# A change to a kernel

A Trainium2 kernel in raw Bass. Each change is traced through the code before it is run; then its result is given, and at the end why.

## The inputs

From the reference program:

~~~python
D_MODEL = 1024
BATCH = 1
SEQ = 256
DEPTH = 2
N_A_LAYERS = DEPTH // 2
N_B_LAYERS = DEPTH - N_A_LAYERS
HG_HEADS = 8
HG_DK = D_MODEL // HG_HEADS
HG_DV = D_MODEL // HG_HEADS
HG_KEY = HG_HEADS * HG_DK
HG_VAL = HG_HEADS * HG_DV
HG_CHUNK = 64
ATT_HEADS = 8
ATT_HD = D_MODEL // ATT_HEADS
ATT_SCALE = ATT_HD ** -0.5
MOBA_BLOCK = 256
MOBA_TOPK = 3
Q_CHUNK = 16
NUM_BUCKETS = 32
MAX_DISTANCE = 1024
N_GROUPS = 4
EXPERTS_PER_GROUP = 8
N_EXPERTS = N_GROUPS * EXPERTS_PER_GROUP
EXPERT_TOPK = 2
EXPERT_FF = D_MODEL // 2
ROW_BLOCK = 128
EPS = 1e-6
kernel_name = 'hgrn2_moba_yoco_hmoe'
_drawn_inputs = setup_inputs
def setup_inputs(seed: int = 0) -> dict:
    key = jax.random.key(seed)
    ks = jax.random.split(key, 24)
    def nrm(k, shape, scale):
        return jax.random.normal(k, shape, jnp.float32) * scale
    res = (2.0 * DEPTH) ** -0.5
    return {
        'x': nrm(ks[0], (BATCH, SEQ, D_MODEL), 1.0),
        'mix_norm': 1.0 + nrm(ks[1], (DEPTH, D_MODEL), 0.05),
        'ffn_norm': 1.0 + nrm(ks[2], (DEPTH, D_MODEL), 0.05),
        'hg_w_in': nrm(ks[3], (N_A_LAYERS, D_MODEL, 2 * HG_KEY + 2 * HG_VAL), D_MODEL ** -0.5),
        'hg_lb': nrm(ks[4], (N_A_LAYERS + 1, HG_KEY), 0.5),
        'hg_o_norm': 1.0 + nrm(ks[5], (N_A_LAYERS, HG_DV), 0.05),
        'hg_w_out': nrm(ks[6], (N_A_LAYERS, HG_VAL, D_MODEL), HG_VAL ** -0.5 * res),
        'kv_norm': 1.0 + nrm(ks[7], (D_MODEL,), 0.05),
        'w_kv': nrm(ks[8], (D_MODEL, 2 * ATT_HEADS * ATT_HD), D_MODEL ** -0.5),
        'k_norm': 1.0 + nrm(ks[9], (ATT_HD,), 0.05),
        'att_w_q': nrm(ks[10], (N_B_LAYERS, D_MODEL, ATT_HEADS * ATT_HD), D_MODEL ** -0.5),
        'q_norm': 1.0 + nrm(ks[11], (N_B_LAYERS, ATT_HD), 0.05),
        'att_w_o': nrm(ks[12], (N_B_LAYERS, ATT_HEADS * ATT_HD, D_MODEL), (ATT_HEADS * ATT_HD) ** -0.5 * res),
        'rel_bias': nrm(ks[13], (NUM_BUCKETS, ATT_HEADS), 0.5),
        'moe_w_group': nrm(ks[14], (DEPTH, D_MODEL, N_GROUPS), D_MODEL ** -0.5),
        'moe_b_group': nrm(ks[15], (DEPTH, N_GROUPS), 0.01),
        'moe_w_expert': nrm(ks[16], (DEPTH, D_MODEL, N_EXPERTS), D_MODEL ** -0.5),
        'moe_b_expert': nrm(ks[17], (DEPTH, N_EXPERTS), 0.01),
        'moe_w_in': nrm(ks[18], (DEPTH, N_EXPERTS, D_MODEL, 2 * EXPERT_FF), D_MODEL ** -0.5),
        'moe_w_out': nrm(ks[19], (DEPTH, N_EXPERTS, EXPERT_FF, D_MODEL), EXPERT_FF ** -0.5 * res),
    }
def setup_inputs(seed=0):
    import zlib
    import numpy as np
    out = dict(_drawn_inputs(seed))
    spreads = {}
    factors = {'kv_norm': 4.582,
     'k_norm': 8.0,
     'q_norm': 5.829,
     'moe_b_group': 6.703,
     'moe_b_expert': 5.332}
    for name, (base, spread) in spreads.items():
        noise = np.random.default_rng([zlib.crc32(name.encode()), seed]).standard_normal(out[name].shape)
        drawn = base * np.exp(spread * noise) if base else spread * noise
        out[name] = __import__('jax').numpy.asarray(drawn.astype(out[name].dtype))
    for name, factor in factors.items():
        out[name] = (out[name] * factor).astype(out[name].dtype)
    return out
~~~

## The kernel

This version passes the check below. Parts that the changes do not touch are left out, as marked.

~~~python
import concourse.bass as bass
from concourse import mybir
from contextlib import ExitStack
FP32 = mybir.dt.float32
I32 = mybir.dt.int32
U8 = mybir.dt.uint8
ALU = mybir.AluOpType
ACT = mybir.ActivationFunctionType
AX = mybir.AxisListType
P = 128
T = 256
TT = T // P
D = 1024
KD = D // P
H = 8
# ... lines 16 to 21 left out
QSCALE = float(P) ** -0.5
# ... lines 23 to 26 left out
QUADS = E // GRP
QC = 3 * GRP
EXTRAS = 3
RING = 8
EXTRA_HOME = {RING: 0, RING + 1: 1, 0: 2}
UN = 2
ITERS = QUADS // UN
TURNS = QC * UN // RING
MAXPASS = T // CAP
MIX0, MOE0 = 0, 10
MIX1 = MOE0 + QC * QUADS - EXTRAS
# ... lines 38 to 44 stand in the diff
LATE = SMALL + 204 + 2 * KD * (NG + E) + P
(POW_MIX0, _, POW_O, _, _, _, POW_FFN0, _, POW_MIX1, _, POW_K, POW_Q, POW_FFN1, _) = range(1, 15)
def build(nc, x, hg_w_in, hg_w_out, w_kv, att_w_q, att_w_o, rel_bias, moe_w_in, moe_w_out, c_turned, c_rows, c_first, c_late, c_masks, c_bucket, c_future, out):
    with ExitStack() as ctx:
        def sb(name, shape, dt=FP32):
            return ctx.enter_context(nc.sbuf_tensor(name, shape, dt))
        def sem(name):
            return ctx.enter_context(nc.semaphore(name))
        ctx.enter_context(nc.allow_non_contiguous_dma(reason="small vectors spread over partitions"))
        ps = ctx.enter_context(nc.psum_tensor("ps", [P, 8, 512], FP32))
        bias_dram = nc.dram_tensor("bias_scratch", (H, P * (NR + 1)), FP32, kind="Internal").ap()
        ring = sb("ring", [P, RING, 4096])
        xs = sb("xs", [P, TT, D])
        first = sb("first", [P, FIRST])
        late = sb("late", [P, LATE])
        ident = first[:, 0:P]
        before = late[:, 0:P]
# ... lines 62 to 65 left out
        wcol = first[:, P:P + 5 * KD].rearrange("p (w k) -> p w k", k=KD)
        wrow = first[:, P + 5 * KD:P + 7 * KD].rearrange("p (l k) -> p l k", k=KD)
        lbl = first[:, P + 7 * KD:FIRST].rearrange("p (a h) -> p a h", h=H)
        lbw = sb("lbw", [P, 6, H])
# ... lines 70 to 75 left out
        rstd = sb("rstd", [P, 18])
        mhalf = sb("mhalf", [P, 18])
        nmax = sb("nmax", [P, H, 2])
        esum = sb("esum", [P, H, 2])
        einv = sb("einv", [P, H, 2])
# ... lines 81 to 84 left out
        def region(i, k=1):
            return work[:, i:i + k, :].rearrange("p r n -> p (r n)")
# ... lines 87 to 94 left out
        v_all = region(6).rearrange("p (a n) -> p a n", n=D)
        gate = region(7).rearrange("p (a n) -> p a n", n=D)
        xn = region(5).rearrange("p (a n) -> p a n", n=D)
        xT = region(5).rearrange("p (k t) -> p k t", t=T)
        squares = region(7).rearrange("p (a n) -> p a n", n=D)
        scale_row = region(7)[:, 0:T]
        scale_diag = region(7)[:, T:2 * T].rearrange("p (a t) -> p a t", t=P)
        osq = region(0).rearrange("p (a n) -> p a n", n=D)
        og = region(1).rearrange("p (a n) -> p a n", n=D)
        oT = region(5).rearrange("p (k t) -> p k t", t=T)
        hkvT = hT
        hqT = region(1).rearrange("p (k t) -> p k t", t=T)
        kn = region(2).rearrange("p (a n) -> p a n", n=D)
        qn = region(3).rearrange("p (a n) -> p a n", n=D)
# ... lines 109 to 114 stand in the diff
        x_out = region(6).rearrange("p (a n) -> p a n", n=D)
        hrT = region(2)[:, 0:1024].rearrange("p (k t) -> p k t", t=P)
        xgT = region(2).rearrange("p (b k s) -> p b k s", b=2, s=P)
        y = region(1)[:, 0:1024]
        en = region(1)[:, 1024:1536]
# ... lines 120 to 144 left out
        future = region(6)[0:H, 1430:1430 + NR]
        brow = region(6)[0:H, 0:NR]
# ... lines 147 to 153 left out
        key_part_in = sem("first_key_rows_in")
# ... lines 155 to 158 left out
        ms_ready, rstd_ready, eps_added = sem("ms_ready"), sem("rstd_ready"), sem("ffn_eps_added")
# ... lines 160 to 166 left out
        hT_dve, hT_act = sem("hT_by_dve"), sem("hT_by_act")
# ... lines 168 to 186 left out
        st_done, s_ready = sem("spread_transposed"), sem("spread_ready")
        down_done, y_ready, c_done = sem("down_done"), sem("y_ready"), sem("combine_done")
        kq_done, sq_done, kqn_ready, tkq_done, kqT_ready = (sem(n) for n in ("kq_done", "kq_squares", "kq_normed",
                                                                             "kq_transposed", "kqT_ready"))
        av_done, av_ready = sem("att_v_done"), sem("att_v_ready")
# ... lines 192 to 197 stand in the diff
                                                "silu", "hid", "ht", "hidT", "y", "ye", "c", "x", "back",
                                                "end")}
              for l in range(2)]
        def chunk(c):
            return ring[:, c % RING, :]
# ... lines 203 to 210 left out
        def home(layer, r, it):
            return extra[EXTRA_HOME[r]] if in_extra(r, it) else chunk(ring_chunk(layer, r, it))
# ... lines 213 to 216 left out
        def up_view(c):
            return chunk(c).rearrange("p (k n) -> p k n", n=512)
        def down_view(c):
            return c.rearrange("p (k n) -> p k n", n=D)
        def rows_view(c):
            return c.rearrange("p (k n) -> p k n", n=2 * FF)
        def rows_of(w, half):
            return w[half * 512:(half + 1) * 512, :].rearrange("(p k) n -> p k n", k=KD // 2)
        def down_rows(w):
            return w.rearrange("(p k) n -> p k n", k=KF)
        def tile_half(lhs, a, j):
# ... lines 228 to 233 stand in the diff
                body(it)
            further_passes()
            body(ITERS - 1)
        def is_int(v, n):
            return type(v) is int and v == n
        block = ctx.enter_context(nc.Block())
        @block.sync
        def _(sp):
            sp.dma_start(first[:], c_first).then_inc(first_in, 16)
            sp.dma_start(xs[:, 0, :], x[0, 0:P, :]).then_inc(x_in[0], 16)
            sp.dma_start(xs[:, 1, :], c_turned).then_inc(x_in[1], 16)
            def expert_read(layer, r, it=0):
                q = layer * QUADS + r // QC
                if r % QC < GRP:
                    return rows_done, it * UN + (q + 1)
                if r % QC < 2 * GRP:
                    return up_done, it * (2 * UN) + (2 * q + 2)
# ... lines 251 to 257 stand in the diff
                return ((f_done, 2), (f_done, 4), (q_done, 2), (q_done, 4), (vg_done, 3), (vg_done, 4), (vg_done, 6),
                        (vg_done, 8), (pr_done, 6), (pr_done, 7))[c]
            def load(c, dst, src):
                if c >= RING:
                    sp.wait_ge(*read(c - RING))
                sp.dma_start(dst, src).then_inc(loaded[c % RING], 16)
            def load_expert(layer, r, dst, src, it):
                c = ring_chunk(layer, r, it)
                if in_extra(r, it):
# ... lines 267 to 271 left out
                    else:
                        sp.wait_ge(pv_done, 4)
                        sp.wait_ge(mx_ready, H)
                    sp.dma_start(dst, src).then_inc(extra_in[EXTRA_HOME[r]], 16)
                    return
                if is_int(it, 0) and c < MOE[layer] + RING:
                    if c - RING in (MIX0 + 8, MIX1 + 6):
                        sp.wait_ge(sums_ready, OUT_SUMS[layer] + 7)
# ... lines 280 to 284 left out
                sp.dma_start(dst, src).then_inc(loaded[c % RING], 16)
# ... lines 286 to 290 left out
            for i, ks in enumerate((slice(0, 2), slice(2, 4), slice(4, KD))):
                sp.dma_start(up_view(MIX0)[:, ks, :], f_cols[:, ks, :])\
# ... lines 293 to 299 left out
            for c, j in enumerate((0, 1, 6, 4, 7, 5)):
# ... lines 301 to 304 left out
            for j in range(2):
                load(MIX0 + 8 + j, rows_view(chunk(MIX0 + 8 + j)), row_half(hg_w_out[0], j))
            def expert_chunk(layer, j, e, copy, c):
                if j < 2:
                    copy(rows_view(c), rows_of(moe_w_in[layer, e], j))
                else:
                    copy(down_view(c), down_rows(moe_w_out[layer, e]))
            def experts(layer):
                def load_freed(r0):
                    for part, ks in ((0, slice(0, 1)), (1, slice(1, KD // 2))):
# ... lines 315 to 318 left out
                        for r in range(r0, r0 + GRP - 1):
                            c = ring_chunk(layer, r, 0)
                            def copy(dst, src):
                                sp.dma_start(dst[:, ks, :], src[:, ks, :])\
                                  .then_inc(loaded[c % RING] if part else first_part_in, 16)
# ... lines 324 to 342 left out
                def load_last_up(it):
                    r = QC * UN - 2 * GRP
                    for part in range(2):
                        ks = slice(part * (KD // 4), (part + 1) * (KD // 4))
                        for x in range(GRP):
# ... lines 348 to 350 left out
                            sp.dma_start(rows_view(chunk(c))[:, ks, :], rows_of(moe_w_in[layer, E - GRP + x], 1)[:, ks, :])\
                              .then_inc(loaded[c % RING] if part else up_part_in, 16)
# ... lines 353 to 364 left out
            def over(layer):
# ... lines 366 to 368 left out
                with sp.If(n > 1):
                    sp.wait_ge(down_done, 2 * ((layer + 1) * QUADS - UN))
                    with sp.Fori(1, n) as b:
                        with sp.Fori(0, QUADS) as q:
                            v = b * QUADS + q - (QUADS - 1)
                            sp.wait_ge(s["x"], v)
                            for j in range(2 * GRP):
                                expert_chunk(layer, j // GRP, q * GRP + j % GRP,
                                             lambda dst, src: sp.dma_start(dst, src).then_inc(s["w"], 16), chunk(j))
                            sp.wait_ge(s["up"], v)
                            for j in range(GRP):
                                expert_chunk(layer, 2, q * GRP + j,
                                             lambda dst, src: sp.dma_start(dst, src).then_inc(s["wd"], 16), chunk(j))
# ... lines 382 to 384 left out
            for i, w in enumerate((w_kv[:, 0:D], att_w_q[0], w_kv[:, D:2 * D], att_w_o[0])):
                half_of = rows_of if i < 3 else row_half
                for j in range(2):
                    if c == MIX1:
                        sp.wait_ge(*read(c - RING))
                        for ks in (slice(0, 2), slice(2, 4)):
                            sp.dma_start(rows_view(chunk(c))[:, ks, :], half_of(w, j)[:, ks, :])\
                              .then_inc(loaded[c % RING] if ks.start else key_part_in, 16)
# ... lines 393 to 403 left out
        def _(pool):
# ... lines 405 to 408 left out
            def root(i, c0, c1):
                pool.wait_ge(ms_ready, i)
                pool.tensor_tensor(rstd[:, c0:c1], ms[:, c0:c1], mhalf[:, c0:c1], ALU.pow).then_inc(rstd_ready, 1)
            def ffn_roots(i):
                for a in range(TT):
                    pool.wait_ge(ms_ready, i + a)
                    pool.tensor_scalar(ms[:, a:a + 1], ms[:, a:a + 1], EPS, None, ALU.add).then_inc(eps_added, 1)
                    eps_steps[0] += 1
                    pool.wait_ge(eps_added, eps_steps[0])
                    pool.tensor_tensor(rstd[:, a:a + 1], ms[:, a:a + 1], mhalf[:, a:a + 1], ALU.pow).then_inc(rstd_ready, 1)
# ... lines 419 to 424 left out
            pool.dma_start(bias_dram.rearrange("h (p n) -> h p n", p=P)[:, :, 0:NR],
                           brow.unsqueeze(1).to_broadcast([H, P, NR])).then_inc(biasout, 16)
# ... lines 427 to 432 left out
            pool.wait_ge(kq_done, 2)
            pool.dma_start(bias, bass.AP(bias_dram.tensor, P - 1, [[NR, P], [P * (NR + 1), H], [1, T]])).then_inc(biasload, 16)
# ... lines 435 to 438 left out
        def _(act):
            def transposed(n, a, bank, dsts):
                act.wait_ge(nt_done, n)
                ts = slice(a * P, (a + 1) * P)
                for dst, w in dsts:
# ... lines 444 to 446 left out
                    i.then_inc(hT_act, 1)
# ... lines 448 to 451 left out
            act.activation(squares[:, 1, :], xs[:, 1, :], ACT.Square, accum_out=ms[:, 1:2]).then_inc(x_squared, 1)
            act.wait_ge(lb_in, 1)
            act.activation(lbw[:, 2:4, :], lbw[:, 0:2, :], ACT.Exp).then_inc(lb_exp, 1)
            for hp in range(4):
                part = f_all[:, hp * 512:(hp + 1) * 512]
# ... lines 457 to 460 left out
                act.activation(part, part if hp < 2 else ps[:, heads_bank(0, hp), :], ACT.Exp, scale=-1.0).then_inc(f_exp, 1)
            for hp in range(4):
                act.wait_ge(q_done, hp + 1)
                act.activation(qp_all[:, hp * 512:(hp + 1) * 512], ps[:, heads_bank(1, hp), :], ACT.Copy,
                               scale=QSCALE).then_inc(q_ready, 1)
            def pack_sources(l):
                m = 1 << l >> 1
                act.wait_ge(upd_ready, l)
                for a in range(TT):
                    part = ks_all.rearrange("p (h a n two m) -> p h a n two m", h=H, a=TT, two=2, m=m)[:, :, a, :, a, :]
                    i = act.copy(sources.rearrange("p h (n two m) -> p h n two m", two=2, m=m)[:, :, :, a, :], part)
                i.then_inc(sources_ready, 1)
            for l, (kind, i) in enumerate(VG):
# ... lines 474 to 477 left out
                if kind:
                    act.activation(gate[:, i % 2, half], ps[:, 4 + l % 4, :], ACT.Exp, scale=-1.0).then_inc(g_exp, 1)
                else:
                    if i == 0:
                        act.wait_ge(biasout, 16)
                    act.copy(v_all[:, i % 2, half], ps[:, 4 + l % 4, :]).then_inc(v_ready, 1)
            act.wait_ge(lev_done, 9)
            act.wait_ge(upd_ready, 8)
            act.copy(scross, ps[:, 0:2, :].rearrange("p b (h t) -> p (b h) t", t=P)).then_inc(cross_ready, 1)
            for g in range(4):
                act.wait_ge(o_done, g + 1)
                act.activation(osq[:, g // 2, (g % 2) * 512:(g % 2 + 1) * 512], ps[:, 4 + g, :],
                               ACT.Square).then_inc(osq_done, 1)
# ... lines 491 to 495 left out
            def hold_first_product(layer):
                act.wait_ge(pr_done, 7 * layer + 1)
                act.copy(first_product, ps[:, 4, :].rearrange("p (q k) -> p k q", k=4)).then_inc(oT_ready, 1)
# ... lines 499 to 501 left out
            def weighted_columns(layer, buf, half, bank):
                for k in range(4):
                    i = act.activation(xgT[:, buf, 4 * half + k, :], ps[:, bank, k * P:(k + 1) * P], ACT.Copy,
                                       scale=wrow[:, layer, 4 * half + k:4 * half + k + 1])
                return i
            def over(layer):
# ... lines 508 to 510 left out
                with act.If(n > 1):
                    with act.Fori(1, n) as b:
                        with act.Fori(0, QUADS) as q:
# ... lines 514 to 518 left out
                            act.copy(spread, ps[:, 4, 0:T]).then_inc(s["sp"], 1)
                            act.wait_ge(s["up"], v)
                            act.activation(en, ps[:, 6, :], ACT.Exp, scale=-1.0).then_inc(s["exp"], 1)
                            act.wait_ge(s["y"], v)
                            act.copy(y, ps[:, 6:8, :].rearrange("p b n -> p (b n)")).then_inc(s["ye"], 1)
                    act.wait_ge(s["end"], 1)
            def moe(layer):
                def router_columns(a):
                    act.wait_ge(nt_done, 2 * ((2, 6)[layer] + a) + 2 - a)
                    act.copy(hrT[:, 4:8, :], ps[:, 2 * a + 1, :].rearrange("p (k t) -> p k t", t=P)).then_inc(hT_act, 1)
                for a in range(TT):
# ... lines 530 to 532 left out
                    act.activation(ps[:, 2 + 2 * a:4 + 2 * a, :].rearrange("p b n -> p (b n)"), xs[:, a, :], ACT.Square, scale=D ** -0.5,
# ... lines 534 to 546 left out
                def body(it):
                    for u in range(UN):
                        q = P0 + u
                        first = is_int(it, 0) and u == 0
                        if not last_quad(it, u) and not first:
# ... lines 552 to 555 left out
                        act.activation(en, ps[:, 6, :], ACT.Exp, scale=-1.0).then_inc(exp_done, 1)
                        if first:
                            gathered(it, u + 1)
                        for half in range(2):
                            act.wait_ge(down_done, it * (2 * UN) + (2 * q + 1 + half))
                            if not (type(it) is int and it * UN + q < 1):
                                act.wait_ge(c_done, it * (4 * UN) + 4 * q)
                            act.copy(y[:, half * 512:(half + 1) * 512], ps[:, 6 + half, :]).then_inc(y_ready, 1)
                act.wait_ge(gat_done, 2 * P0 + 2)
                weighted_columns(layer, 0, 1, 1).then_inc(xg_ready, 2)
                over_quads(act, body, lambda: over(layer))
            moe(0)
# ... lines 568 to 581 stand in the diff
                    act.activation(dst[:, 2 * b:2 * b + 2, :], ps[:, i0 + b, :].rearrange("p (k t) -> p k t", t=T),
                                   ACT.Copy, scale=kqcol[:, w:w + 1]).then_inc(kqT_ready, 1)
            def att_v(i):
                act.wait_ge(av_done, i + 1)
                act.activation(v_all[:, i % 2, (i // 2) * 512:(i // 2 + 1) * 512], ps[:, i, :], ACT.Copy,
                               scale=rstd[:, XR + i % 2:XR + i % 2 + 1]).then_inc(av_ready, 1)
# ... lines 588 to 593 left out
            def prob_T(h):
                act.wait_ge(pt_done, h + 1)
                act.copy(probT[:, h, :], ps[:, 4 + h % 4, 0:NR]).then_inc(pT_ready, 1)
            def heads_o(b):
                act.wait_ge(pv_done, b + 1)
                act.copy(oT[:, 2 * b:2 * b + 2, :], ps[:, b, :].rearrange("p (k t) -> p k t", t=T))\
# ... lines 600 to 606 left out
            for h in range(4, H):
# ... lines 608 to 620 left out
        def _(dve):
            steps = [0]
            def link(ins):
                steps[0] += 1
                ins.then_inc(dv, 1)
                dve.wait_ge(dv, steps[0])
            def mean_ready(c0, c1, width):
                dve.tensor_scalar(ms[:, c0:c1], ms[:, c0:c1], 1.0 / width, EPS, ALU.mult, ALU.add)\
                   .then_inc(ms_ready, 1)
            def rms(i, c0, c1, width, meanwhile=lambda: None):
                mean_ready(c0, c1, width)
                meanwhile()
                dve.wait_ge(rstd_ready, i)
            def transposed(n, a, bank, dsts):
                dve.wait_ge(nt_done, 2 * n + 1)
                ts = slice(a * P, (a + 1) * P)
                for dst, w in dsts:
                    src = ps[:, bank, :].rearrange("p (k t) -> p k t", t=P)
                    dve.tensor_tensor(dst[:, 0:4, ts], src, wcol[:, w, 0:4].unsqueeze(2).to_broadcast([P, 4, P]),
                                      ALU.mult).then_inc(hT_dve, 1)
            def loaded_in(c):
                dve.wait_ge(loaded[c % RING], 16 * (c // RING + 1))
            def column_difference(c, n):
                loaded_in(c)
                dve.tensor_tensor(quarter(c, 0, 1), quarter(c, 0, 1), quarter(c, 0, 0), ALU.subtract).then_inc(sums_ready, 1)
# ... lines 646 to 651 stand in the diff
                partial = A[1][0]
                n = OUT_SUMS[layer]
                def add(a, half, bank, op=ALU.add):
                    dst = x_rows[:, a, 4 * half:4 * half + 4, :]
                    return dve.tensor_tensor(dst, dst, in_rows(ps[:, bank, :]), op)
                def add_partial(a, half):
                    dst = x_rows[:, a, 4 * half:4 * half + 4, :]
                    return dve.tensor_tensor(dst, dst, partial, ALU.add)
# ... lines 660 to 663 left out
                dve.tensor_tensor(out_diff, A[0][0], A[1][0], ALU.subtract)
                dve.tensor_tensor(A[1][0], A[1][0], A[1][1], ALU.add).then_inc(sums_ready, 1)
                dve.wait_ge(sums_ready, n + 2)
                dve.wait_ge(pr_done, 7 * layer + 1)
                dve.tensor_tensor(A[0][0], A[1][0], A[0][0], ALU.subtract).then_inc(sums_ready, 1)
                dve.wait_ge(oT_ready, 5 * layer + 5)
                added(add(0, 0, 4), 1)
                dve.wait_ge(sums_ready, n + 3)
                dve.wait_ge(pr_done, 7 * layer + 2)
                dve.tensor_tensor(A[0][1], A[0][1], A[0][0], ALU.subtract).then_inc(sums_ready, 1)
                added(add(0, 0, 5), 2)
                dve.wait_ge(pr_done, 7 * layer + 3)
                dve.tensor_tensor(B[0][1], B[1][1], B[0][1], ALU.subtract).then_inc(sums_ready, 1)
                dve.wait_ge(sums_ready, n + 5)
                dve.tensor_tensor(B[0][0], B[0][1], B[0][0], ALU.subtract).then_inc(sums_ready, 1)
                link(add(0, 1, 6))
                link(add(1, 1, 6))
                dve.wait_ge(pr_done, 7 * layer + 4)
                link(add(0, 1, 7))
                dve.wait_ge(pr_done, 7 * layer + 5)
                link(dve.tensor_tensor(partial, first_product, in_rows(ps[:, 4, :]), ALU.add))
                added(add_partial(0, 1), 3)
                dve.tensor_tensor(B[1][0], B[0][1], B[1][0], ALU.subtract).then_inc(sums_ready, 1)
                yield
                dve.wait_ge(pr_done, 7 * layer + 6)
                link(dve.tensor_tensor(partial, partial, in_rows(ps[:, 5, :]), ALU.add))
# ... lines 690 to 693 left out
                added(add(1, 0, 7, ALU.subtract), 5)
                yield
            def projected_and_routed(layer, c, lhs):
                def router_columns(a):
                    dve.wait_ge(nt_done, 2 * ((2, 6)[layer] + a) + a + 1)
                    dve.tensor_copy(hrT[:, 0:4, :], ps[:, 2 * a, :].rearrange("p (k t) -> p k t", t=P)).then_inc(hT_dve, 1)
                if layer == 0:
                    dve.wait_ge(x_natural, 16)
                sums = projection_sums(layer, c, lhs)
# ... lines 703 to 711 left out
            def routed(layer, a):
                dve.wait_ge(rt_done, 2 * layer + a + 1)
                dve.wait_ge(rstd_ready, (POW_FFN0, POW_FFN1)[layer] + a)
# ... lines 715 to 768 left out
            for a in range(TT):
                dve.wait_ge(rstd_ready, POW_MIX0 + a)
                dve.tensor_scalar(scale_diag[:, a, :], ident, rstd[:, a:a + 1], None, ALU.mult).then_inc(diag_ready, 1)
# ... lines 772 to 774 left out
            dve.wait_ge(hT_act, 2)
            dve.wait_ge(hT_dve, 2)
            dve.tensor_tensor(hT, xT, scale_row.unsqueeze(1).to_broadcast([P, KD, T]), ALU.mult).then_inc(row_ready, 1)
            link(dve.tensor_tensor(lbw[:, 4, :], lbl[:, 0, :], lbl[:, 1, :], ALU.max))
            dve.tensor_tensor(lbw[:, 0:2, :], lbl, lbw[:, 4:5, :].to_broadcast([P, 2, H]),
                              ALU.subtract).then_inc(lb_in, 1)
# ... lines 781 to 785 left out
            for hp in range(4):
                sl = slice(hp * 512, (hp + 1) * 512)
                if hp < 2:
                    dve.wait_ge(f_done, hp + 1)
                    dve.tensor_tensor(f_all[:, sl].rearrange("p (h t) -> p h t", t=T), ps[:, 2 * hp:2 * hp + 2, 0:T],
                                      scale_row.unsqueeze(1).to_broadcast([P, 2, T]), ALU.mult).then_inc(f_scaled, 1)
# ... lines 792 to 799 left out
                dve.tensor_scalar(ks_all[:, sl], f_all[:, sl], -1.0, 1.0, ALU.mult, ALU.add).then_inc(k_ready, 1)
                if hp == 1:
                    dve.wait_ge(rb_in, 16 * 3)
                    dve.wait_ge(rb_done, 1)
                    dve.tensor_tensor(brow, ps[0:H, 7, 0:NR], future, ALU.add).then_inc(rb_ready, 1)
            def level(l):
# ... lines 806 to 809 left out
                else:
# ... lines 811 to 813 left out
                    def scaled(v, a, block):
                        part = v.rearrange("p (h a n two m) -> p h a n two m", h=H, a=TT, two=2, m=m)[:, :, a, :, block, :]
# ... lines 816 to 824 left out
                if l == 0:
                    scored = ps[:, 0:4, :].rearrange("p b (h t) -> p (b h) t", t=P)
                    dve.copy_predicated(sdiag, masks[:, 0:1, :].to_broadcast([P, 2 * H, P]), scored).then_inc(pred_done, 1)
# ... lines 828 to 864 left out
            for a in range(TT):
                o_squares(2 * a)
                o_squares(2 * a + 1)
                for g in (2 * a, 2 * a + 1):
                    dve.wait_ge(rstd_ready, POW_O + g)
# ... lines 870 to 876 left out
            def passes(layer):
# ... lines 878 to 883 left out
                dve.tensor_scalar(nblk[:, layer:layer + 1], nblf[:, 0:1], 1.0, None, ALU.add).then_inc(nblk_ready, 1)
            def over(layer):
# ... lines 886 to 888 left out
                with dve.If(n > 1):
                    dve.tensor_scalar(shifted, pos, 0.0, None, ALU.add).then_inc(s["shift"], 1)
                    dve.wait_ge(s["shift"], 1)
                    dve.memset(mark[:, 2:3], 0.0).then_inc(s["x"], 1)
                    with dve.Fori(1, n) as b:
                        dve.tensor_scalar(shifted, shifted, -float(CAP), None, ALU.add).then_inc(s["shift"], 1)
                        dve.wait_ge(s["shift"], b + 1)
                        dve.memset(mark[:, 4:5], 0.0)
                        with dve.Fori(0, QUADS) as q:
# ... lines 898 to 905 left out
                            dve.tensor_scalar(en, en, 1.0, None, ALU.add).then_inc(s["silu"], 1)
# ... lines 907 to 930 left out
            def moe(layer):
                P0 = layer * QUADS
                def silu(it, u):
                    q = P0 + u
                    dve.wait_ge(exp_done, it * UN + (q + 1))
                    dve.tensor_scalar(en, en, 1.0, None, ALU.add).then_inc(den_ready, 1)
# ... lines 937 to 965 left out
                def weigh(it, u):
# ... lines 967 to 970 left out
                    dve.tensor_tensor(pickw, pick, wgt[:, it * UN + u].unsqueeze(3).to_broadcast([P, TT, GRP, BLK]),
# ... lines 972 to 983 left out
            def add_experts(layer, half):
                for a in range(TT):
                    dve.wait_ge(c_done, 4 * (layer + 1) * QUADS - 3 + 2 * half + a)
                    dst = x_rows[:, a, 4 * half:4 * half + 4, :]
                    if layer == 0:
                        dve.tensor_tensor(dst, dst, in_rows(ps[:, 2 * a + half, :]), ALU.add).then_inc(moe_added, 1)
                    else:
                        dve.tensor_tensor(x_out[:, a, half * 512:(half + 1) * 512].rearrange("p (q k) -> p q k", k=4),
                                          dst.rearrange("p k q -> p q k"),
                                          ps[:, 2 * a + half, :].rearrange("p (q k) -> p q k", k=4), ALU.add)\
                           .then_inc(moe_added, 1)
            def first_columns(dst, w):
                for a in range(TT):
                    dve.wait_ge(nt_done, 8 + a + 1)
                    dve.tensor_tensor(dst[:, 0:4, a * P:(a + 1) * P], ps[:, 4 + 2 * a, :].rearrange("p (k t) -> p k t", t=P),
                                      wcol[:, w, 0:4].unsqueeze(2).to_broadcast([P, 4, P]), ALU.mult).then_inc(hT_dve, 1)
            moe(0)
# ... lines 1001 to 1006 stand in the diff
                                              scalar=0.0, op0=ALU.mult, op1=ALU.add,
                                              accum_out=ms[:, XR + b:XR + b + 1]))
# ... lines 1009 to 1020 stand in the diff
                    j = dve.tensor_scalar(rstd[:, a * H:(a + 1) * H], rstd[:, a * H:(a + 1) * H],
# ... lines 1022 to 1034 stand in the diff
                    bank = 4 + h % 4
                    dve.wait_ge(sc_done, h + 1)
                    dve.tensor_tensor(prob[:, h, 0:P], ps[:, bank, 0:P], bias[:, h, P:T], ALU.add)
                    link(dve.tensor_tensor(prob[:, h, P:NR], ps[:, bank, P:NR], bias[:, h, :], ALU.add))
                    dve.tensor_reduce(nmax[:, h, 0:1], prob[:, h, 0:P], AX.X, ALU.max, negate=True)
                    dve.tensor_reduce(nmax[:, h, 1:2], prob[:, h, P:NR], AX.X, ALU.max, negate=True)\
# ... lines 1041 to 1047 left out
            projected_and_routed(1, MIX1 + 6, oT)
# ... lines 1049 to 1052 left out
        def _(pe):
            def mm(o, l, r, start=True, stop=True):
                return pe.matmul(o, l, r, start=start, stop=stop)
            def tr(o, i):
                return pe.transpose(o, i, ident)
            def arrived(c, it=0):
                pe.wait_ge(loaded[c % RING], it * (16 * TURNS) + 16 * (c // RING + 1))
            def transposes(n, a, bank, src, half_in=lambda half: None):
                for k in range(KD):
                    if k % 4 == 0:
                        half_in(k // 4)
                    i = tr(ps[:, bank + k // 4, (k % 4) * P:(k % 4 + 1) * P], src[:, a, k * P:(k + 1) * P])
                    if k % 4 == 3:
                        i.then_inc(nt_done, 1)
            def project(c, lhs, bank, a, signal):
                arrived(c)
                for k in range(KD):
                    i = mm(ps[:, bank, :], lhs[:, k, a * P:(a + 1) * P], up_view(c)[:, k, :], k == 0, k == KD - 1)
                i.then_inc(signal, 1)
            def project_rows(c, j, lhs, bank, a, half):
                arrived(c)
                for k in range(KD // 2):
                    i = mm(ps[:, bank, :], lhs[:, j * (KD // 2) + k, a * P:(a + 1) * P],
                           rows_view(chunk(c))[:, k, half * 512:(half + 1) * 512],
                           j == 0 and k == 0, j == 1 and k == KD // 2 - 1)
                return i
            def product(bank, left, right, ks=range(4)):
                for k in ks:
                    i = mm(ps[:, bank, :], left[:, k, :], right[:, k, :], k == 0, k == 3)
                return i
            def keep_busy(n, bank):
                for i in range(n):
                    mm(ps[:, bank, 384:512], ones[:], ones[:])
# ... lines 1086 to 1091 left out
            for k in range(KD):
                if k == 0:
                    pe.wait_ge(hT_dve, 2)
                if k == KD // 2:
                    pe.wait_ge(hT_act, 2)
                    pe.wait_ge(diag_ready, 2)
                    mm(ps[:, 7, 0:T], ones[:], scale_diag.rearrange("p a t -> p (a t)")).then_inc(row_done, 1)
# ... lines 1099 to 1109 left out
            mm(ps[0:H, 7, 0:NR], rbw, bucket).then_inc(rb_done, 1)
# ... lines 1111 to 1166 left out
            def out_and_router(layer, n, c, lhs):
# ... lines 1168 to 1186 left out
                product(4, A[0][0], B[0][0]).then_inc(pr_done, 1)
# ... lines 1188 to 1191 left out
                product(5, A[0][1], B[1][0]).then_inc(pr_done, 1)
                pe.wait_ge(sums_ready, s + 2)
                product(6, A[1][0], B[0][1]).then_inc(pr_done, 1)
                pe.wait_ge(sums_ready, s + 4)
                product(7, A[0][1], B[1][1]).then_inc(pr_done, 1)
                pe.wait_ge(sums_ready, s + 5)
                pe.wait_ge(x_added, x + 1)
                pe.wait_ge(oT_ready, 5 * layer + 5)
                product(4, A[0][0], B[0][1]).then_inc(pr_done, 1)
                pe.wait_ge(x_added, x + 2)
                row_columns(0, 0)
                pe.wait_ge(sums_ready, s + 6)
                product(5, out_diff, B[0][0]).then_inc(pr_done, 1)
                pe.wait_ge(x_added, x + 3)
                row_columns(0, 1)
                pe.wait_ge(sums_ready, s + 7)
                product(7, A[1][1], B[1][0], range(1))
                router(layer, 0)
                product(7, A[1][1], B[1][0], range(1, 4)).then_inc(pr_done, 1)
# ... lines 1211 to 1214 left out
                mm(ps[:, 6, 0:E], before, asg[:, 0, :]).then_inc(pos_done, 1)
# ... lines 1216 to 1219 left out
            def router(layer, a):
                ks = list(range(4, 8)) + list(range(4)) if a else range(KD)
                for n, k in enumerate(ks):
                    if k == 0:
                        pe.wait_ge(hT_dve, (3, 9)[layer] + a)
                    if k == KD // 2:
                        pe.wait_ge(hT_act, (3, 9)[layer] + a)
# ... lines 1227 to 1295 left out
            def moe(layer, meanwhile=lambda a: None):
# ... lines 1297 to 1323 left out
                mm(ps[:, 7, 0:E], before, asg[:, 1, :], False, True).then_inc(pos_done, 1)
# ... lines 1325 to 1336 left out
                def body(it):
                    for u in range(UN):
# ... lines 1339 to 1353 left out
                        first = is_int(it, 0) and u == 0
                        if first:
# ... lines 1356 to 1366 left out
                            mm(ps[:, 0, 0:E], ones[:], asg[:, 1, :], False, True).then_inc(count_done, 1)
# ... lines 1368 to 1373 left out
                        if not last and not first:
# ... lines 1375 to 1382 left out
                        if first:
# ... lines 1384 to 1386 left out
                        if first:
# ... lines 1388 to 1400 left out
                        if not last:
# ... lines 1402 to 1404 left out
                            for half in range(2):
                                for a in range(TT):
                                    combine(it, u, a, half, first, False)
# ... lines 1408 to 1418 left out
                        for a in range(TT):
                            meanwhile(a)
                            combine(it, u, a, 1, False, True)
                over_quads(pe, body, lambda: over(layer))
            def columns_T(half, a):
                pe.wait_ge(moe_added, 2 * half + a + 1)
                for k in range(4 * half, 4 * half + 4):
# ... lines 1426 to 1455 stand in the diff
                    if a == 0:
                        pe.wait_ge(kqn_ready, n0 + 2)
                    for h in range(H):
                        i = tr(ps[:, bank0 + h // 2, (h % 2) * T + a * P:(h % 2) * T + (a + 1) * P],
                               src[:, a, h * P:(h + 1) * P])
                        if a and h % 2:
                            i.then_inc(tkq_done, 1)
            def att_v(part):
                j, half = part // 2, part % 2
                if j == 0:
                    pe.wait_ge(kqT_ready, 2 * half + 2)
                for a in range(TT):
                    i = project_rows(MIX1 + 4 + j, j, hkvT, 2 * half + a, a, half)
                    if j:
                        i.then_inc(av_done, 1)
            def scores(h):
                if h >= 4:
                    pe.wait_ge(mx_ready, h - 3)
                bank = 4 + h % 4
                mm(ps[:, bank, 0:P], qT[:, h, 0:P], kT[:, h, 0:P])
                mm(ps[:, bank, P:NR], qT[:, h, P:T], kT[:, h, :]).then_inc(sc_done, 1)
# ... lines 1477 to 1485 left out
            def probs_v(b):
                pe.wait_ge(pT_ready, 2 * b + 2)
                for h in (2 * b, 2 * b + 1):
                    o = (h % 2) * T
                    mm(ps[:, b, o:o + T], v_all[:, 0, h * P:(h + 1) * P], probT[:, h, 0:T], True, False)
                    i = mm(ps[:, b, o + P:o + T], v_all[:, 1, h * P:(h + 1) * P], probT[:, h, T:NR], False, True)
                i.then_inc(pv_done, 1)
            heads_transposes(kn, 0, 0)
            att_v(0)
            heads_transposes(qn, 4, 2)
# ... lines 1496 to 1500 left out
            for h in range(4, H):
# ... lines 1502 to 1511 left out
            out_and_router(1, 6, MIX1 + 6, oT)
            moe(1)
_INS = ['x', 'hg_w_in', 'hg_w_out', 'w_kv', 'att_w_q', 'att_w_o', 'rel_bias', 'moe_w_in', 'moe_w_out']
def constants(v):
# ... lines 1516 to 1539 left out
    first = np.concatenate(
# ... lines 1541 to 1550 left out
    first, late = (np.ascontiguousarray(a, dtype=np.float32) for a in (first, late))
# ... lines 1552 to 1577 left out
~~~

## The check

Each version is built for the chip and then run in the instruction-level simulator with its race detector on. The run must end, and the outputs must be finite and agree with the reference within bounds. A version can fail by a data race, a semaphore race, a deadlock, NaN or inf, wrong values, a read of memory that it has not written, or a refusal by the build. The simulator fills memory that was never written with NaN and refuses most reads of bytes that still belong to an earlier tile.

## Change 1, to the kernel above

~~~diff
--- before.py
+++ after.py
@@ -38,7 +38,8 @@
 MOE1 = MIX1 + 8
 MOE = [MOE0, MOE1]
 NR = 3 * P
-OUT_SUMS = (0, 7)
+KQ_SUMS, KQ_COPIED = (7, 14), (0, 3)
+OUT_SUMS = (0, 21)
 XR = 16
 FIRST = P + 7 * KD + 2 * H
 SMALL = P + BLK + E
@@ -109,6 +110,8 @@
         kT = region(4).rearrange("p (h t) -> p h t", t=T)
         qT = region(5).rearrange("p (h t) -> p h t", t=T)
         bias = region(7).rearrange("p (h s) -> p h s", s=T)
+        kq_rows = (kn, qn)
+        kq_squares = region(6).rearrange("p (a n) -> p a n", n=D)
         prob = region(2, 2)[:, 0:H * NR].rearrange("p (h s) -> p h s", s=NR)
         probT = region(0, 2)[:, 0:H * NR].rearrange("p (h s) -> p h s", s=NR)
         x_rows = xs[:].rearrange("p a (k q) -> p a k q", k=KD)
@@ -192,6 +195,7 @@
         sc_done, mx_ready, ex_done, pn_ready = (sem(n) for n in ("scores_done", "max_ready", "probs_exp",
                                                                  "probs_ready"))
         pt_done, pT_ready, pv_done = sem("probs_transposed"), sem("probT_ready"), sem("pv_done")
+        copied, kq_final = sem("products_copied"), sem("kq_rows_final")
         sums_ready = sem("quarter_sums_ready")
         out_done = sem("out_done")
         ov = [{n: sem(f"over{l}_{n}") for n in ("w", "wd", "shift", "picked", "pick", "gat", "xg", "st", "sp", "up", "exp",
@@ -228,6 +232,8 @@
             return lhs[:, 4 * j:4 * j + 4, a * P:(a + 1) * P]
         def quarter(c, j, half):
             return rows_view(chunk(c + j))[:, :, half * 512:(half + 1) * 512]
+        def four_sums(i):
+            return region(i).rearrange("p (s k t) -> p s k t", s=4, t=P)
         def over_quads(eng, body, further_passes):
             body(0)
             with eng.Fori(1, ITERS - 1) as it:
@@ -251,7 +257,7 @@
                 return down_done, it * (2 * UN) + (2 * q + 2)
             def read(c):
                 if c >= MIX1:
-                    return ((kq_done, 1), (kq_done, 4), (kq_done, 5), (kq_done, 8), (av_done, 1), (av_done, 4),
+                    return ((kq_done, 7), (kq_done, 7), (kq_done, 14), (kq_done, 14), (av_done, 1), (av_done, 4),
                             (pr_done, 13), (pr_done, 14))[c - MIX1]
                 if c >= MOE0:
                     return expert_read(0, c - MOE0 + EXTRAS)
@@ -568,14 +574,24 @@
             for dst, w in ((hkvT, 1), (hqT, 2)):
                 for a in range(TT):
                     transposed(8 + 2 + a + 1, a, 4 + 2 * a, [(dst, w)])
-            for i in range(8):
-                dst = (kn, qn)[i // 4]
-                half, a = (i % 4) // 2, i % 2
-                act.wait_ge(kq_done, i + 1)
-                if i < TT:
-                    act.wait_ge(rstd_ready, POW_MIX1 + a)
-                act.activation(dst[:, a, half * 512:(half + 1) * 512], ps[:, (i // 4) * 4 + 2 * a + half, :],
-                               ACT.Square, scale=rstd[:, XR + a:XR + a + 1]).then_inc(sq_done, 1)
+            def rows_and_squares(m):
+                dst = kq_rows[m]
+                act.wait_ge(kq_done, 7 * m + 1)
+                act.copy(dst[:, 1, 0:512], ps[:, 4 * m, :]).then_inc(copied, 1)
+                act.wait_ge(kq_done, 7 * m + 3)
+                for a in range(TT):
+                    act.copy(dst[:, a, 512:D], ps[:, 4 * m + 2, :]).then_inc(copied, 1)
+                for n, (a, half) in enumerate(((0, 0), (0, 1), (1, 1), (1, 0))):
+                    act.wait_ge(kq_final, 4 * m + n + 1)
+                    if m == 0:
+                        act.wait_ge(rstd_ready, POW_MIX1 + a)
+                    if m and n == 0:
+                        act.wait_ge(rstd_ready, POW_K)
+                    cs = slice(half * 512, (half + 1) * 512)
+                    act.activation(kq_squares[:, a, cs], dst[:, a, cs], ACT.Square,
+                                   scale=rstd[:, XR + a:XR + a + 1]).then_inc(sq_done, 1)
+            rows_and_squares(0)
+            rows_and_squares(1)
             def heads_T(i0, dst, w):
                 for b in range(4):
                     act.wait_ge(tkq_done, i0 + b + 1)
@@ -646,6 +662,13 @@
                 dve.wait_ge(sums_ready, n + 1)
             def in_rows(v):
                 return v.rearrange("p (q k) -> p k q", k=4)
+            def tile_sums(lhs, S, n):
+                dve.tensor_tensor(S[:, 2], tile_half(lhs, 0, 0), tile_half(lhs, 1, 0), ALU.subtract)
+                dve.tensor_tensor(S[:, 0], tile_half(lhs, 1, 0), tile_half(lhs, 1, 1), ALU.add).then_inc(sums_ready, 1)
+                dve.wait_ge(sums_ready, n + 2)
+                dve.tensor_tensor(S[:, 1], S[:, 0], tile_half(lhs, 0, 0), ALU.subtract).then_inc(sums_ready, 1)
+                dve.wait_ge(sums_ready, n + 3)
+                dve.tensor_tensor(S[:, 3], tile_half(lhs, 0, 1), S[:, 1], ALU.subtract).then_inc(sums_ready, 1)
             def projection_sums(layer, c, lhs):
                 A = [[tile_half(lhs, a, j) for j in range(2)] for a in range(TT)]
                 B = [[quarter(c, j, half) for half in range(2)] for j in range(2)]
@@ -1001,6 +1024,11 @@
             add_experts(0, 0)
             first_columns(hkvT, 1)
             add_experts(0, 1)
+            dve.wait_ge(key_part_in, 16)
+            column_difference(MIX1, KQ_SUMS[0])
+            dve.wait_ge(hT_dve, 6)
+            dve.wait_ge(hT_act, 6)
+            tile_sums(hkvT, four_sums(4), KQ_SUMS[0])
             dve.wait_ge(moe_added, 4)
             for b in range(TT):
                 link(dve.tensor_tensor_reduce(out=xn[:, b, :], in0=xs[:, b, :], in1=xs[:, b, :], scale=1.0,
@@ -1009,12 +1037,37 @@
                 mean_ready(XR + b, XR + b + 1, D)
             first_columns(hqT, 2)
             dve.wait_ge(rstd_ready, POW_MIX1 + 1)
-            def head_norm(i0, dst, i):
-                for j in range(4):
-                    half, a = j // 2, j % 2
-                    dve.wait_ge(sq_done, i0 + j + 1)
+            def rows_of_heads(m, meanwhile):
+                c, dst, bank = MIX1 + 2 * m, kq_rows[m], 4 * m
+                def part(a, half):
+                    return dst[:, a, half * 512:(half + 1) * 512]
+                held = part(1, 0)
+                dve.wait_ge(kq_done, 7 * m + 2)
+                dve.wait_ge(copied, KQ_COPIED[m] + 1)
+                dve.tensor_tensor(part(0, 0), held, ps[:, bank + 1, :], ALU.add).then_inc(kq_final, 1)
+                dve.wait_ge(kq_done, 7 * m + 3)
+                dve.tensor_tensor(quarter(c, 0, 1), quarter(c, 1, 1), quarter(c, 0, 1), ALU.subtract).then_inc(sums_ready, 1)
+                dve.wait_ge(sums_ready, KQ_SUMS[m] + 5)
+                for j in range(2):
+                    dve.tensor_tensor(quarter(c, j, 0), quarter(c, 0, 1), quarter(c, j, 0), ALU.subtract).then_inc(sums_ready, 1)
+                dve.wait_ge(kq_done, 7 * m + 4)
+                dve.wait_ge(copied, KQ_COPIED[m] + 3)
+                link(dve.tensor_tensor(part(0, 1), part(0, 1), ps[:, bank + 3, :], ALU.add))
+                dve.wait_ge(kq_done, 7 * m + 5)
+                link(dve.tensor_tensor(held, held, ps[:, bank, :], ALU.add))
+                dve.tensor_tensor(part(0, 1), part(0, 1), held, ALU.add).then_inc(kq_final, 1)
+                dve.wait_ge(kq_done, 7 * m + 6)
+                link(dve.tensor_tensor(held, held, ps[:, bank + 1, :], ALU.add))
+                dve.tensor_tensor(part(1, 1), part(1, 1), held, ALU.add).then_inc(kq_final, 1)
+                meanwhile()
+                dve.wait_ge(kq_done, 7 * m + 7)
+                dve.tensor_tensor(held, held, ps[:, bank + 2, :], ALU.subtract).then_inc(kq_final, 1)
+            def head_norm(m, i):
+                dst = kq_rows[m]
+                for j, (a, half) in enumerate(((0, 0), (0, 1), (1, 1), (1, 0))):
+                    dve.wait_ge(sq_done, 4 * m + j + 1)
                     link(dve.tensor_reduce(ms[:, a * H + half * 4:a * H + half * 4 + 4],
-                                           dst[:, a, half * 512:(half + 1) * 512]
+                                           kq_squares[:, a, half * 512:(half + 1) * 512]
                                            .rearrange("p (h n) -> p h n", n=P), AX.X, ALU.add))
                 rms(i, 0, TT * H, P)
                 for a in range(TT):
@@ -1022,13 +1075,18 @@
                                           rstd[:, XR + a:XR + a + 1], None, ALU.mult)
                 link(j)
                 for a in range(TT):
-                    dve.tensor_tensor(dst[:, a, :].rearrange("p (h n) -> p h n", n=P),
-                                      ps[:, i0 + 2 * a:i0 + 2 * a + 2, :].rearrange("p b (h n) -> p (b h) n", n=P),
-                                      rstd[:, a * H:(a + 1) * H].unsqueeze(2).to_broadcast([P, H, P]),
+                    heads = dst[:, a, :].rearrange("p (h n) -> p h n", n=P)
+                    dve.tensor_tensor(heads, heads, rstd[:, a * H:(a + 1) * H].unsqueeze(2).to_broadcast([P, H, P]),
                                       ALU.mult).then_inc(kqn_ready, 1)
-            head_norm(0, kn, POW_K)
-            head_norm(4, qn, POW_Q)
-            column_difference(MIX1 + 6, OUT_SUMS[1])
+            def query_tile_sums():
+                column_difference(MIX1 + 2, KQ_SUMS[1])
+                dve.wait_ge(hT_dve, 8)
+                dve.wait_ge(hT_act, 8)
+                tile_sums(hqT, four_sums(5), KQ_SUMS[1])
+            rows_of_heads(0, query_tile_sums)
+            head_norm(0, POW_K)
+            rows_of_heads(1, lambda: None)
+            head_norm(1, POW_Q)
             dve.wait_ge(biasload, 16)
             for h in range(H + 1):
                 if h < H:
@@ -1426,30 +1484,40 @@
                     i = tr(ps[:, 4 + 2 * a + half, (k % 4) * P:(k % 4 + 1) * P], xs[:, a, k * P:(k + 1) * P])
                 i.then_inc(nt_done, 1)
             moe(0, lambda a: columns_T(0, a))
-            def first_keys(a, half, ks):
-                for k in ks:
-                    mm(ps[:, 2 * a + half, :], hkvT[:, k, a * P:(a + 1) * P],
-                       rows_view(chunk(MIX1))[:, k, half * 512:(half + 1) * 512], k == 0, False)
-            pe.wait_ge(key_part_in, 16)
-            for a in range(TT):
-                pe.wait_ge(hT_dve, 5 + a)
-                first_keys(a, 0, range(2))
-            arrived(MIX1)
-            for a in range(TT):
-                first_keys(a, 0, range(2, 4))
-            for a in range(TT):
-                columns_T(1, a)
-            for a in range(TT):
-                first_keys(a, 1, range(4))
-            pe.wait_ge(hT_act, 6)
-            for i in range(4):
-                project_rows(MIX1 + 1, 1, hkvT, 2 * (i % 2) + i // 2, i % 2, i // 2).then_inc(kq_done, 1)
-            pe.wait_ge(hT_dve, 8)
-            pe.wait_ge(hT_act, 8)
-            for i in range(4):
-                project_rows(MIX1 + 2, 0, hqT, 4 + 2 * (i % 2) + i // 2, i % 2, i // 2)
-            for i in range(4):
-                project_rows(MIX1 + 3, 1, hqT, 4 + 2 * (i % 2) + i // 2, i % 2, i // 2).then_inc(kq_done, 1)
+            def keys_or_queries(m, lhs, S, first):
+                c, bank, s = MIX1 + 2 * m, 4 * m, KQ_SUMS[m]
+                first(bank, tile_half(lhs, 0, 0), quarter(c, 0, 0)).then_inc(kq_done, 1)
+                arrived(c + 1)
+                pe.wait_ge(hT_act, 5 + 3 * m)
+                product(bank + 1, tile_half(lhs, 0, 1), quarter(c, 1, 0)).then_inc(kq_done, 1)
+                pe.wait_ge(sums_ready, s + 2)
+                product(bank + 2, S[:, 0], quarter(c, 0, 1)).then_inc(kq_done, 1)
+                pe.wait_ge(sums_ready, s + 4)
+                product(bank + 3, S[:, 3], quarter(c, 1, 1)).then_inc(kq_done, 1)
+                pe.wait_ge(sums_ready, s + 5)
+                pe.wait_ge(copied, KQ_COPIED[m] + 1)
+                product(bank, S[:, 1], quarter(c, 0, 1)).then_inc(kq_done, 1)
+                pe.wait_ge(sums_ready, s + 6)
+                pe.wait_ge(kq_final, 4 * m + 1)
+                product(bank + 1, S[:, 2], quarter(c, 0, 0)).then_inc(kq_done, 1)
+                pe.wait_ge(sums_ready, s + 7)
+                pe.wait_ge(copied, KQ_COPIED[m] + 3)
+                product(bank + 2, tile_half(lhs, 1, 1), quarter(c, 1, 0)).then_inc(kq_done, 1)
+            def first_keys(bank, left, right):
+                pe.wait_ge(key_part_in, 16)
+                pe.wait_ge(hT_dve, 5)
+                product(bank, left, right, range(2))
+                for a in range(TT):
+                    columns_T(1, a)
+                arrived(MIX1)
+                return product(bank, left, right, range(2, 4))
+            def first_queries(bank, left, right):
+                arrived(MIX1 + 2)
+                pe.wait_ge(hT_dve, 8)
+                pe.wait_ge(hT_act, 8)
+                return product(bank, left, right)
+            keys_or_queries(0, hkvT, four_sums(4), first_keys)
+            keys_or_queries(1, hqT, four_sums(5), first_queries)
             def heads_transposes(src, bank0, n0):
                 for a in range(TT):
                     pe.wait_ge(kqn_ready, n0 + a + 1)
~~~

### Trace

1. The diff, hunk by hunk.
- Constants: `KQ_SUMS = (7, 14)` and `KQ_COPIED = (0, 3)` are new, and `OUT_SUMS` goes from (0, 7) to (0, 21).
- Views: `kq_rows = (kn, qn)` (regions 2, 3) and `kq_squares` (region 6).
- Semaphores: `copied`, `kq_final`.
- `four_sums(i)`: a region cut into four [4, 128] tiles.
- `read(c)`: the four key and query chunks now free at kq_done 7, 7, 14, 14.
- ACT: `rows_and_squares` copies banks 4m and 4m+2, then squares into region 6.
- DVE: `tile_sums` is new.
- DVE after `add_experts(0, 1)`: a column difference on MIX1 and tile sums in region 4.
- DVE: `rows_of_heads` is new and `head_norm` is rewritten. `column_difference(MIX1 + 6, OUT_SUMS[1])` is removed, and `query_tile_sums` is added.
- PE: sixteen `project_rows`-style blocks become seven products per matrix, in banks 4m to 4m+3.

2. Is the seven-product algebra right? DVE gives T1 = B01-B00, S[2] = A00-A10, S[0] = A10+A11, S[1] = S[0]-A00, S[3] = A01-S[1]. Then quarter(0,1) becomes T2 = B11-T1, quarter(0,0) becomes T2-B00 = B11-B01, and quarter(1,0) becomes T4 = T2-B10. PE order: P1 = A00·B00, P2 = A01·B10, P5 = S[0]·T1, P3 = S[3]·B11, P6 = S[1]·T2, P7 = S[2]·(B11-B01), P4 = A11·T4. Rows: (0,0) = P1+P2; (0,1) = P5+P3+P1+P6; (1,1) = P5+P1+P6+P7; (1,0) = P1+P6+P7-P4. These are the four Winograd results, so values hold.

3. Products against the in-place sums. T2 overwrites T1 after `dve.wait_ge(kq_done, 7 * m + 3)`, which is P5, the last reader of T1. B00 and B10 are overwritten after P1 and P2, also covered by 3. P2's `arrived(c + 1)` precedes that count, so B11 is loaded when DVE reads it. T2 is re-read on the same engine after `dve.wait_ge(sums_ready, KQ_SUMS[m] + 5)`; that is needed because the Vector page of the Trainium skill says its drain does not make a same-engine read-after-write safe.

4. PSUM for m=0. Bank 0 is P1, copied by ACT (copied 1), then P6 after `pe.wait_ge(copied, KQ_COPIED[m] + 1)`. Bank 1 is P2, read by DVE (kq_final 1), then P7 after `kq_final, 4 * m + 1`. Bank 2 is P5, copied twice (copied 3), then P4 after that count. Bank 3 is used once. Before this, bank 0 held an expert combine; hT_dve 5 follows its DVE add. Banks 1 to 3 are protected by `columns_T(1, a)`, which waits moe_added 3 and 4. For m=1, banks 4 to 7 carried the transposes, and `hT_dve, 8` with `hT_act, 8` closes them.

5. ACT and DVE handshake. kq_final for m=0 runs (0,0)=1, (0,1)=2, (1,1)=3, (1,0)=4, the order of the ACT loop. For m=1 it is 5 to 8. `copied` reaches 3, then 6. ACT overwrites region 6 for m=1 only after `act.wait_ge(rstd_ready, POW_K)`, and DVE lets the key root start only after its last reduce of those squares. ACT needs nothing of m=1 before final 4, so no cycle arises there.

6. Does the early tile sum block PE? DVE waits hT_act 6, which needs `columns_T(1, a)`. PE reaches it after key_part_in and hT_dve 5, both available earlier in DVE's order. No cycle.

7. Now the sums_ready ledger; every printed increment is DVE's. Layer 0 output ends at 7 (OUT_SUMS[1] was 7 in the passing code). Keys: column difference 8, tile sums 9, 10, 11, then T2 12, and 13, 14. `query_tile_sums` runs inside `rows_of_heads(0, ...)` after 14: 15, 16, 17, 18. Queries: 19, 20, 21. This matches n = 21 for the last projection.

8. Layer 1 output projection, n = 21. Printed increments in `projection_sums` are: A[1][0] sum, A[0][0], A[0][1], B[0][1], B[0][0], B[1][0], six in number. The load waits for `OUT_SUMS[layer] + 7`, and the body waits `n + 2` right after the first of the six. So one earlier increment, the column difference, is required. Before the change it came from `column_difference(MIX1 + 6, OUT_SUMS[1])`. The diff deletes that line and adds calls for MIX1 and MIX1 + 2 only.

9. Could left-out lines supply it? Lines 660 to 663 of `projection_sums` and 703 to 711 are not printed, nor are 1041 to 1047. They are unchanged, though. Had any of them made the difference for MIX1 + 6, the passing version would have subtracted B00 twice and counted eight increments, with wrong values. The passing version made it exactly once, through the removed line. The new version therefore makes it zero times.

10. The consequence, followed by hand. sums_ready stands at 21 when `projection_sums(1, ...)` starts. `dve.tensor_tensor(A[1][0], A[1][0], A[1][1], ALU.add).then_inc(sums_ready, 1)` raises it to 22. The next line is `dve.wait_ge(sums_ready, n + 2)`, that is 23. DVE is the only engine that raises this semaphore, and it is the engine now waiting. PE stops no later than `pe.wait_ge(sums_ready, s + 2)`, and SP's wait for 28 for a layer 1 chunk is never met.

11. Remaining places. `four_sums(5)` is written after the linked xn reductions, and qT is written there after kq_done 14. v_all is rewritten in region 6 by ACT's `att_v`; the PE lines ordering it after the query reductions are partly left out, though `heads_transposes(qn, 4, 2)` waits for query rows. `heads_transposes(kn, 0, 0)` waits kqn_ready, after every DVE read of banks 0 to 3. No operand breaks a rule: GPSIMD gets no PSUM, and each DVE op has at most one PSUM input.

12. Weighing. The key and query part traces clean in values, counts and banks. The lost column difference of the second output projection is certain on every schedule: DVE waits for 23 with 22 reached. Wrong values from the undifferenced B01 would come later and cannot be reached. The forecast is a hang in the layer 1 output projection.

Verdict before the run: it deadlocks (chance of passing: 4 in 100).

### Result

The version deadlocked.

~~~text
DeadlockException: Deadlock detected!
simulate(): machine quiescent with 52 timeline(s) still parked — deadlock:
  core 0 I-1005: parked on SemWait { wait: SyncWait { sync_type: semaphore, id: 126, ant_name: Some("ms_ready"), wait_mode: sem_ge_imm, wait_value: Some(13), wait_reg: None }, receive_overhead_ns: 35 }
  core 0 I-1429: parked on SemWait { wait: SyncWait { sync_type: semaphore, id: 129, ant_name: Some("residual_added"), wait_mode: sem_ge_imm, wait_value: Some(8), wait_reg: None }, receive_overhead_ns: 8 }
[cut]
~~~

## Trying a fix

Steps 8 to 10 found it. In the cut message, `ms_ready` 13 is `POW_FFN1`, the layer 1 root; `residual_added` 8 is likely the third layer 1 addition. Neither printed wait is DVE's own wait for 23 at step 10; both are downstream of it.

~~~diff
--- before.py
+++ after.py
@@ -1088,4 +1088,5 @@
             rows_of_heads(1, lambda: None)
             head_norm(1, POW_Q)
+            column_difference(MIX1 + 6, OUT_SUMS[1])
             dve.wait_ge(biasload, 16)
             for h in range(H + 1):
~~~

The restored call raises `sums_ready` from 21 to 22, its own wait for `n + 1` holds, and the six later sums reach 28, the count the load needs. It also gives the fifth and later products their B01-B00. Its chunk depends only on layer 0 expert reads, so no cycle appears. The remaining risk is a second fault in the new key and query products or in unprinted waits on the renumbered `kq_done`, which the hang could have hidden. Chance of passing: 85 in 100.

The patched version passed the check.

The pass confirms that the missing call was the fault; the patched version was not run on a chip. It cures the hang, gives up nothing of the change and adds no order that the projection did not already need. The reading of `residual_added`, and which engine raises `ms_ready` to 13, rest on left-out lines. The forecast's "the fifth and later products" is wrong in issue order: `product(6, A[1][0], B[0][1])`, issued third, already reads B01-B00. No other printed place needs mending.

## Why change 1 failed

The rule comes from the code: a wait cannot pass if its count is never reached, and here the waiting engine is the one whose later instructions would raise it. Before the change, the deleted call both formed the difference and supplied the count. A chip would hang too (not run); the Trainium skill's page on debugging hangs lists an unsatisfiable set of semaphore waits among the usual causes.

The trace in hindsight. Steps 8 to 10 decided it, and their count holds.

Step 9 reasoned about left-out lines from the fact that the earlier version passes, and the one-line repair bears that inference out. Step 10's claim that only DVE raises `sums_ready` rests on the printed lines. Step 11 left the region 6 order before `att_v` partly open; the passing run raised no race there, which settles the doubt for the simulator only. The key and query products, which the trace found clean, stand unchanged in the patched version.

To carry over. When a change renumbers a shared counting semaphore or removes calls that raise one, list each deleted call's increment and data effect, and find who now supplies both to every later user that the diff leaves untouched.
